# A change to a kernel

A Trainium2 kernel in raw Bass. Each change is traced through the code before it is run; then its result is given, and at the end why.

## The inputs

From the reference program:

~~~python
D_MODEL = 4096
BATCH = 1
SEQ = 256
DEPTH = 1
D_MIX = D_MODEL
MLSTM_WIDTH = D_MIX // 2
MLSTM_HEADS = 4
MLSTM_V_DIM = MLSTM_WIDTH // MLSTM_HEADS
MLSTM_QK_DIM = MLSTM_V_DIM // 2
MLSTM_QK_WIDTH = MLSTM_HEADS * MLSTM_QK_DIM
MLSTM_CHUNK = 64
CONV_WIDTH = 4
NSA_WIDTH = D_MIX - MLSTM_WIDTH
NSA_HEAD_DIM = 128
NSA_HEADS = NSA_WIDTH // NSA_HEAD_DIM
NSA_KV_GROUPS = 4
NSA_HPG = NSA_HEADS // NSA_KV_GROUPS
NSA_KV_WIDTH = NSA_KV_GROUPS * NSA_HEAD_DIM
CMP_BLOCK = 32
CMP_STRIDE = 16
SLC_BLOCK = 64
SLC_TOP_N = 16
WINDOW = 512
QUERY_BLOCK = 64
FORCE_BONUS = 1000.0
REL_BUCKETS = 32
REL_MAX_EXACT = REL_BUCKETS // 2
REL_MAX_DISTANCE = 1024
RMS_EPS = 1e-6
NEG_LOGIT = -1e30
SPLIT_SIZES = (
    MLSTM_QK_WIDTH, MLSTM_QK_WIDTH, MLSTM_WIDTH, MLSTM_WIDTH, MLSTM_WIDTH,
    MLSTM_HEADS, MLSTM_HEADS,
    NSA_WIDTH,
    NSA_KV_WIDTH, NSA_KV_WIDTH,
    NSA_KV_WIDTH, NSA_KV_WIDTH,
    NSA_KV_WIDTH, NSA_KV_WIDTH,
    3 * NSA_HEADS,
    NSA_WIDTH,
)
def setup_inputs(seed: int = 0) -> dict:
    key = jax.random.key(seed)
    ks = jax.random.split(key, 16)
    nrm = jax.random.normal
    f32 = jnp.float32
    return {
        "x": nrm(ks[0], (BATCH, SEQ, D_MODEL), f32),
        "norm_gain": 1.0 + 0.02 * nrm(ks[1], (D_MODEL,), f32),
        "w_in": nrm(ks[2], (D_MODEL, IN_COLS), f32) * D_MODEL ** -0.5,
        "w_conv": nrm(ks[3], (CONV_WIDTH, 2 * MLSTM_QK_WIDTH), f32) * CONV_WIDTH ** -0.5,
        "b_igate": 0.1 * nrm(ks[4], (MLSTM_HEADS,), f32),
        "b_fgate": 3.0 + 0.5 * nrm(ks[5], (MLSTM_HEADS,), f32),
        "mlstm_norm_gain": 1.0 + 0.02 * nrm(ks[6], (MLSTM_WIDTH,), f32),
        "cmp_k_pos": 0.1 * nrm(ks[7], (CMP_BLOCK, NSA_HEAD_DIM), f32),
        "cmp_k_w1": nrm(ks[8], (CMP_BLOCK, NSA_HEAD_DIM, NSA_HEAD_DIM), f32) * (CMP_BLOCK * NSA_HEAD_DIM) ** -0.5,
        "cmp_k_w2": nrm(ks[9], (NSA_HEAD_DIM, NSA_HEAD_DIM), f32) * NSA_HEAD_DIM ** -0.5,
        "cmp_v_pos": 0.1 * nrm(ks[10], (CMP_BLOCK, NSA_HEAD_DIM), f32),
        "cmp_v_w1": nrm(ks[11], (CMP_BLOCK, NSA_HEAD_DIM, NSA_HEAD_DIM), f32) * (CMP_BLOCK * NSA_HEAD_DIM) ** -0.5,
        "cmp_v_w2": nrm(ks[12], (NSA_HEAD_DIM, NSA_HEAD_DIM), f32) * NSA_HEAD_DIM ** -0.5,
        "rel_bias": 0.5 * nrm(ks[13], (REL_BUCKETS, NSA_HEADS), f32),
        "w_out": nrm(ks[14], (D_MIX, D_MODEL), f32) * D_MIX ** -0.5,
        "final_norm_gain": 1.0 + 0.02 * nrm(ks[15], (D_MODEL,), f32),
    }
def setup_inputs(seed=0):
    import zlib
    import numpy as np
    out = dict(_drawn_inputs(seed))
    spreads = {}
    factors = {'norm_gain': 3.787,
     'b_igate': 8.0,
     'mlstm_norm_gain': 7.184,
     'cmp_k_pos': 8.0,
     'cmp_k_w1': 2.716,
     'cmp_k_w2': 2.771,
     'cmp_v_pos': 5.289,
     'final_norm_gain': 2.826}
    for name, (base, spread) in spreads.items():
        noise = np.random.default_rng([zlib.crc32(name.encode()), seed]).standard_normal(out[name].shape)
        drawn = base * np.exp(spread * noise) if base else spread * noise
        out[name] = jnp.asarray(drawn.astype(out[name].dtype))
    for name, factor in factors.items():
        out[name] = (out[name] * factor).astype(out[name].dtype)
    return out
~~~

## The kernel

This version passes the check below. Parts that the changes do not touch are left out, as marked.

~~~python
import math
from contextlib import ExitStack
import numpy as np
import concourse.bass as bass
from concourse import mybir
F32 = mybir.dt.float32
F32R = mybir.dt.float32r
ALU = mybir.AluOpType
ACT = mybir.ActivationFunctionType
AX = mybir.AxisListType.X
P = 128
T = 256
TT = T // P
D = 4096
KT_IN = D // P
BW = 512
PAIRS = KT_IN // 2
RING = 4
LOADED = 32
LOOKAHEAD = 3
HEADS_M, QK_M, V_M = 4, 256, 512
GROUPS, HPG, DH = 4, 4, 128
HEADS_A = GROUPS * HPG
N_CMP, CMP_L, CMP_S = 15, 32, 16
BUCKETS = 32
EPS = 1e-6
NEG = -1e30
# ... lines 28 to 33 left out
N_IF, N_GATE = 2 * HEADS_M, 3 * HEADS_A
N_SMALL = N_IF + N_GATE
B_KV, B_Q0, B_NSA, B_MLSTM, B_OUT = 0, 6, 7, 15, 30
# ... lines 37 to 42 left out
def mixed_block():
    steps, extras = [], list(range(EXTRA))
    for c in range(PAIRS):
        if c % 2 == 1 or c >= 2 * SMALL_PAIRS:
            steps.append((extras.pop(0), None))
        steps.append((None, c))
# ... lines 49 to 65 stand in the diff
    def enter(self, i, per):
# ... lines 67 to 72 left out
        return v if self.i is None else self.i * self.per + v
# ... lines 74 to 80 stand in the diff
            return ctx.enter_context(nc.sbuf_tensor(name, [parts, cols], dt))
        def sem(name):
            return ctx.enter_context(nc.semaphore(name))
# ... lines 84 to 93 left out
        lhs_hi = sb("lhs_hi", KT_IN * T, F32R)[:, :].rearrange("p (k t) -> p k t", t=T)
# ... lines 95 to 104 left out
        lhs_lo = nc.alloc_sbuf_tensor_at("lhs_lo", [P, KT_IN * T], F32R, offset=lhs_lo_start)[
# ... lines 106 to 109 left out
        w_split = sb("w_split", 2 * RING * 2 * BW, F32R)[:, :].rearrange("p (s c) -> p s c", s=2)
        w_hi, w_lo = w_split[:, 0], w_split[:, 1]
# ... lines 112 to 124 stand in the diff
                for j, part in enumerate(("hi", "lo"))] for i, kind in enumerate("kv")]
# ... lines 126 to 129 left out
        Z = 32
        stage = at("stage", Z, TT * BW)[:, :].rearrange("p (a c) -> p a c", a=TT)
        ebuf = at("ebuf", Z + 4, TT * BW)[:, :].rearrange("p (a c) -> p a c", a=TT)
        gate_buf = at("gate_buf", Z + 8, TT * BW)[:, :].rearrange("p (a c) -> p a c", a=TT)
        toe = at("toe", Z + 12, HPG * T)
        v_split = at("v_split", Z + 16, 2 * 2 * TT * BW, F32R)[:, :].rearrange(
            "p (s j a c) -> p s j a c", s=2, j=2, a=TT)
        v_hi, v_lo = v_split[:, 0], v_split[:, 1]
# ... lines 138 to 149 stand in the diff
        conv_in = at("conv_in", Z + 16, 4 * PADT)[:, :].rearrange("p (c t) -> p c t", t=PADT)
# ... lines 151 to 168 left out
        hid_e = at("hid_e", Z + 40.5, 2 * 64)
# ... lines 170 to 180 stand in the diff
        w2, b_if = const["w2"], const["b_if"]
        bias_c = const["bias_c"].rearrange("p (a n h) -> p a n h", a=TT, h=HEADS_A)
# ... lines 183 to 201 left out
        acc = [[bank("acc_a0"), bank("acc_a1")], [bank("acc_b0"), bank("acc_b1")]]
# ... lines 203 to 208 stand in the diff
        half_in = sem("half_in")
# ... lines 210 to 212 left out
        consts_in = sem("consts_in")
# ... lines 214 to 223 left out
        pre_pe, pre_dve, pre_act, pre_pool = [sem(f"pre_{e}") for e in ("pe", "dve", "act", "pool")]
        ht_ready = sem("ht_ready")
        ht_hi = sem("ht_hi")
        ht_lo = sem("ht_lo")
# ... lines 228 to 233 left out
        s_ready = sem("s_ready")
# ... lines 235 to 238 left out
        pt_hi_done = sem("pt_hi_done")
        pt_lo_done = sem("pt_lo_done")
        o_ready = sem("o_ready")
        o_done = sem("o_done")
# ... lines 243 to 248 stand in the diff
        nm_done = sem("nm_done")
# ... lines 250 to 270 left out
        ym_done = sem("ym_done")
# ... lines 272 to 285 left out
        Y_COLS = D // 4
        LAST = (N_OUT - 1) * BW
        XC = 512
        T_CK, T_CV, T_SK, T_WK, T_AQ, T_MQK = 0, 1, 2, 3, 4, 8
# ... lines 290 to 295 left out
        def _(sp):
# ... lines 297 to 319 left out
            sp.dma_start(slot_of(0, 0, 1), w_all[0:P, 0:BW]).then_inc(half_in, 16)
# ... lines 321 to 331 left out
            fetch_xt(6)
# ... lines 333 to 338 stand in the diff
                fetch_x(i)
# ... lines 340 to 347 left out
            for t, done in enumerate((y0_done, y1_done)):
                for i in range(4):
                    cols = slice(i * Y_COLS, (i + 1) * Y_COLS)
                    sp.wait_ge(done, i + 1)
                    if (t, i) == (0, 3):
                        sp.wait_ge(y0_last, 1)
                    sp.dma_start(y_dram[:, t, cols], res[:, t, cols]).then_inc(stored, 16)
            sp.wait_ge(stored, 2 * 4 * 16)
        @block.tensor
        def _(pe):
            extra = 0
            def passes(dst, a, b, start, stop):
                pe.matmul(dst, a[0], b[0], start=start, stop=False)
                pe.matmul(dst, a[0], b[1], start=False, stop=False)
                return pe.matmul(dst, a[1], b[0], start=False, stop=stop)
            def two_products(dst, n, a, both, start, stop):
                pe.matmul(dst[:, 0:2 * n], a[0], both, start=start, stop=False)
                return pe.matmul(dst[:, 0:n], a[1], both[:, 0], start=False, stop=stop)
# ... lines 366 to 389 left out
            def transpose_stage(event, b):
                pe.wait_ge(acc0_free, b + 1)
                pe.wait_ge(acc1_free, b + 1)
                if not isinstance(event, int) or event > 0:
                    pe.wait_ge(tr_lo, event)
                for cc in range(4):
                    for t in range(TT):
                        o = (cc % 2) * T + t * P
                        last = pe.transpose((bv, bx)[cc // 2][:, o:o + P],
                                            stage[:, t, cc * P:(cc + 1) * P], ident)
                last.then_inc(tr_done, 1)
# ... lines 401 to 403 left out
            def early_pair(c):
# ... lines 405 to 427 left out
                pe.wait_ge(ht_hi, c)
# ... lines 429 to 431 left out
                pe.wait_ge(ht_lo, c + 1)
# ... lines 433 to 439 left out
                early_pair(c)
# ... lines 441 to 447 stand in the diff
                    for k in range(SMALL_K):
                        kk = i * SMALL_K + k
                        col = (q % RING) * 2 * BW + k * N_SMALL
# ... lines 451 to 455 left out
            def compressor_pair(q, j, i):
                for m in range(CMP_PL):
                    at_ = i * CMP_PL + m
                    cols = slice((q % RING) * 2 * BW, (q % RING + 1) * 2 * BW)
# ... lines 460 to 542 left out
            stream(5, 1, {1: [window_key_block]})
# ... lines 544 to 554 stand in the diff
                            for m in (k_hi, k_lo)]
                    passes(halves(bx)[:, :, 0:n], q, keys, True, True)
# ... lines 557 to 599 stand in the diff
                    last = pe.matmul((by, bz)[i // 4][:, (i % 4) * P:(i % 4 + 1) * P],
# ... lines 601 to 630 left out
            def head(h, blocks, last={}):
                pieces = head_pieces(h)
# ... lines 633 to 661 stand in the diff
                pair(B_OUT + 1, c, 1, ((acc0_free, B_OUT), (acc1_free, B_OUT)))
# ... lines 663 to 681 left out
        def _(act):
            chain = Count()
            extra = 0
            def link(ins):
                chain.n += 1
                ins.then_inc(act_chain, 1)
                act.wait_ge(act_chain, chain.value())
# ... lines 689 to 712 left out
            def transposed(event, dst):
                act.wait_ge(tr_done, event + 1)
                act.activation(dst(0), tiles(bv[:, :]), ACT.Copy)
                act.activation(dst(1), tiles(bx[:, :]), ACT.Copy).then_inc(tr_hi, 1)
            def staged_values(b, dst):
                act.wait_ge(acc1_free, b + 1)
                act.wait_ge(acc0_free, b + 1)
                act.activation(dst, stage[:, :, :], ACT.Copy).then_inc(v_split_hi, 1)
            act.wait_ge(warm_set, 1)
            act.activation(spare[:, 1:2], warm[:, 0:1].bitcast(F32), ACT.Copy)
            def first_hi(c):
# ... lines 724 to 726 left out
                for kk in (2 * c, 2 * c + 1):
                    last = act.activation(lhs_hi[:, kk, :], x_t[:, kk, :], ACT.Copy,
# ... lines 729 to 736 stand in the diff
                                          ACT.Copy, scale=gain_mix[:, kk:kk + 1])
                last.then_inc(ht_hi, 1)
            act.wait_ge(half_in, 16)
            act.activation(w_hi[:, 0:BW], w_raw[:, 0:BW], ACT.Copy).then_inc(half_hi, 1)
            act.wait_ge(w_loaded[0], LOADED)
            act.activation(w_hi[:, BW:2 * BW], w_raw[:, BW:2 * BW], ACT.Copy).then_inc(hi_done, 1)
# ... lines 743 to 746 left out
            for c in range(PAIRS):
# ... lines 748 to 750 left out
                if c >= PAIRS - 8:
                    i, t = divmod(c - (PAIRS - 8), 2)
                    act.wait_ge(x_in[2 * i], 16)
# ... lines 754 to 760 stand in the diff
            act.dma_start(toe[:, :], toe_bias[:, 0:HPG * T]).then_inc(toe_in, 16)
            def positions_hi():
                act.activation(cin[0][0][:, GROUPS * T:], pos_t[:, 0:CMP_L], ACT.Copy)
                act.activation(cin[1][0][:, GROUPS * T:], pos_t[:, CMP_L:2 * CMP_L], ACT.Copy
                               ).then_inc(pre_act, 1)
# ... lines 766 to 769 left out
            def small_exponentials():
                act.wait_ge(pre_dve, 4)
                act.activation(g_sig[:, :, :], small[:, :, N_IF:], ACT.Exp, scale=-1.0
                               ).then_inc(pre_act, 1)
                link(act.activation(log_f[:, :, :], f_abs[:, :, :], ACT.Exp, scale=-1.0))
                act.activation(log_f[:, :, :], log_f[:, :, :], ACT.Ln, bias=1.0
                               ).then_inc(pre_act, 1)
            def hidden_exponentials():
                act.wait_ge(pre_dve, 5)
                act.activation(hid_e[:, :], hid[:, :], ACT.Exp, scale=-1.0).then_inc(pre_act, 1)
# ... lines 780 to 786 stand in the diff
                               ).then_inc(pre_act, 1)
# ... lines 788 to 807 left out
            act.wait_ge(v_split_lo, 2)
# ... lines 809 to 815 stand in the diff
                        act.activation(halves(lg)[:, b, 0:n], halves(lg)[:, b, 0:n], ACT.Exp,
                                       bias=nmax[:, 1 + b:2 + b], accum_out=rsum[:, 1 + b:2 + b])
# ... lines 818 to 828 stand in the diff
                def gate_exp():
                    act.wait_ge(acc1_free, 2 * g + (B_NSA + 1))
                    act.wait_ge(acc0_free, 2 * g + (B_NSA + 1))
                    act.activation(ebuf[:, :, :], gate_buf[:, :, :], ACT.Exp, scale=-1.0
                                   ).then_inc(az_e, 1)
                def next_bias():
                    act.wait_ge(l_done, g * UNITS + UNITS)
                    act.dma_start(toe[:, :], toe_bias[:, bass.ds((g + 1) * HPG * T, HPG * T)]
                                  ).then_inc(toe_in, 16)
                entries = [(2, lambda: transposed(g + T_AQ, lambda i: q_hi[:, 2 * i:2 * i + 2, :])),
                           (16, take_gate), (17, gate_exp)]
                for u in range(UNITS):
# ... lines 841 to 846 stand in the diff
            def group(g, last=False):
                b, pieces = 2 * g + B_NSA, group_pieces(g, last)
                for n in range(2):
                    stream(b + n, {s - n * PAIRS: f for s, f in pieces.items()
                                   if n * PAIRS <= s < (n + 1) * PAIRS}, first=True)
                act.wait_ge(tr_done, g + (T_AQ + 1))
                take(b + 1, 0, stage[:, 0, :])
# ... lines 854 to 902 left out
            def head(h, blocks, last={}):
                b, pieces = 4 * h + B_MLSTM, head_pieces(h)
                pieces[3] = {1: [lambda: silu_gate(h)]}
                for c, late in last.items():
                    pieces[2].setdefault(c, []).extend(late)
                stage_free = ((tr_done, h + (T_MQK + 1)), (v_split_lo, h + 3), None,
                              (mz_done, h + 1))
                for n in range(blocks):
                    stream(b + n, pieces.get(n))
                    if stage_free[n] is not None:
                        act.wait_ge(*stage_free[n])
                    take(b + n, 1 - n % 2, stage[:, 0, :])
# ... lines 915 to 964 left out
        def _(dve):
            chain = Count()
            extra = 0
            def link(ins):
                chain.n += 1
                ins.then_inc(dve_chain, 1)
                dve.wait_ge(dve_chain, chain.value())
# ... lines 972 to 1006 left out
            def sigmoid(ready, buf, done, slots):
                flat_buf = flat(buf)
                def piece(i):
                    if i == 0:
                        dve.wait_ge(*ready)
                        link(dve.tensor_scalar(flat_buf, flat_buf, 1.0, None, ALU.add))
                    part = flat_buf[:, i * 256:(i + 1) * 256]
                    last = dve.reciprocal(part, part)
                    if i == 3:
                        last.then_inc(done, 1)
                return [(n, lambda i=i: piece(i)) for i, n in enumerate(slots)]
# ... lines 1018 to 1023 left out
            def first_lo(c):
                if c == 0:
                    dve.wait_ge(first_x_hi, 1)
                else:
                    dve.wait_ge(ht_hi, c)
                for kk in (2 * c, 2 * c + 1):
                    last = dve.scalar_tensor_tensor(
                        lhs_lo[:, kk, :], x_t[:, kk, :], gain_t[:, kk:kk + 1],
                        lhs_hi[:, kk, :].bitcast(F32), ALU.mult, ALU.subtract)
# ... lines 1033 to 1038 stand in the diff
                        lhs_lo[:, kk, :], (by, bz)[c % 2][:, k * T:(k + 1) * T],
                        gain_mix[:, kk:kk + 1], lhs_hi[:, kk, :].bitcast(F32), ALU.mult,
                        ALU.subtract)
                last.then_inc(ht_lo, 1)
# ... lines 1043 to 1049 left out
            dve.tensor_tensor(w_lo[:, 0:BW], w_raw[:, 0:BW], w_hi[:, 0:BW].bitcast(F32),
                              ALU.subtract).then_inc(half_lo, 1)
            dve.wait_ge(hi_done, 1)
            dve.tensor_tensor(w_lo[:, BW:2 * BW], w_raw[:, BW:2 * BW],
                              w_hi[:, BW:2 * BW].bitcast(F32), ALU.subtract).then_inc(lo_done, 1)
# ... lines 1055 to 1058 left out
            for c in range(PAIRS):
# ... lines 1060 to 1066 stand in the diff
            take(0, 0, stage[:, 1, :])
            def positions_lo():
                dve.wait_ge(pre_act, 2)
# ... lines 1070 to 1100 left out
            def hidden():
# ... lines 1102 to 1115 left out
                for j in range(2):
                    last = dve.tensor_scalar(hid[:, j * 64:(j + 1) * 64],
                                             hid[:, j * 64:(j + 1) * 64], hid_b[:, j:j + 1], None,
# ... lines 1119 to 1124 stand in the diff
                dve.scalar_tensor_tensor(log_f[:, :, :], small[:, :, HEADS_M:N_IF], 0.0,
# ... lines 1126 to 1129 left out
            def decay_columns():
                dve.wait_ge(pre_pe, 3)
                link(dve.tensor_copy(f_cum[:, :, :], bx[:, 0:8].rearrange("p (a h) -> p a h", a=TT)))
                dve.tensor_tensor(a_col[:, :, :], small[:, :, 0:HEADS_M], f_cum[:, :, :],
                                  ALU.subtract).then_inc(pre_dve, 1)
# ... lines 1135 to 1142 stand in the diff
                dve.tensor_tensor_scan(m_row[:, :], a_row[:, :], a_row[:, :], 0.0, ALU.max,
# ... lines 1144 to 1170 left out
            dve.wait_ge(v_split_lo, 2)
# ... lines 1172 to 1178 stand in the diff
                        dve.wait_ge(toe_in, g * 16 + 16)
                    dve.wait_ge(s_ready, g * UNITS + u + 1)
# ... lines 1181 to 1189 left out
                    link(dve.scalar_tensor_tensor(lg_c, by[:, NP16:NP16 + N_CMP], DH ** -0.5, lg_c,
                                                  ALU.mult, ALU.add))
# ... lines 1192 to 1205 stand in the diff
                    link(dve.reciprocal(coef[:, :], rsum[:, :]))
                    link(dve.tensor_tensor(coef[:, :], coef[:, :], flat(g_sig)[
                        :, bass.ds(3 * (g * HPG + hh) + t * N_GATE, 3)], ALU.mult))
                    for b in range(2):
                        dve.tensor_scalar(halves(lg)[:, b, 0:n], halves(lg)[:, b, 0:n],
                                          coef[:, 1 + b:2 + b], None, ALU.mult)
                    dve.scalar_tensor_tensor(lg[:, 512:512 + N_CMP], lg[:, 512:512 + N_CMP],
# ... lines 1213 to 1234 stand in the diff
            def group(g):
                b, pieces = 2 * g + B_NSA, group_pieces(g)
                for n in range(2):
                    stream(b + n, {s - n * PAIRS: f for s, f in pieces.items()
                                   if n * PAIRS <= s < (n + 1) * PAIRS}, first=True)
                dve.wait_ge(tr_done, g + (T_AQ + 1))
                take(b + 1, 0, stage[:, 1, :])
# ... lines 1242 to 1244 left out
            chain.leave(GROUPS - 1)
# ... lines 1246 to 1251 stand in the diff
                for i, bk in enumerate((by, bz)):
# ... lines 1253 to 1332 left out
            def head(h, blocks, last={}):
                b, pieces = 4 * h + B_MLSTM, head_pieces(h)
                for c, late in last.items():
                    pieces[2].setdefault(c, []).extend(late)
                pieces[3] = piece_map(*silu_gate(h), (8, lambda: head_output(h)))
                stage_free = ((tr_done, h + (T_MQK + 1)), (v_split_lo, h + 3), (mo_e, h + 1),
                              (mz_done, h + 1))
                for n in range(blocks):
                    stream(b + n, pieces.get(n))
                    dve.wait_ge(*stage_free[n])
                    take(b + n, 1 - n % 2, stage[:, 1, :])
# ... lines 1344 to 1398 left out
        def _(pool):
            chain = Count()
            def link(ins):
                chain.n += 1
                ins.then_inc(pool_chain, 1)
                pool.wait_ge(pool_chain, chain.value())
# ... lines 1405 to 1408 left out
            rsqrt_mean(rstd[:, :], ss[:, :], D, m_half[:, :]).then_inc(pre_pool, 1)
            pool.memset(gate_buf[:, 0, 0:1], 0.0).then_inc(az_free, 1)
# ... lines 1411 to 1413 left out
            def group(g):
# ... lines 1415 to 1424 stand in the diff
            def head(h):
                pool.wait_ge(conv_r, h + 1)
                pool.tensor_tensor(qk[:, :, :], qk[:, :, :], qk_sig, ALU.mult
                                   ).then_inc(qk_done, 1)
                pool.wait_ge(ssm_done, h + 1)
                link(pool.tensor_tensor(hr[:, :], ssm[:, :], eps_m[:, :], ALU.add))
                link(pool.tensor_tensor(hr[:, :], hr[:, :], inv_m[:, :], ALU.mult))
                pool.tensor_tensor(hr[:, :], hr[:, :], m_half[:, :], ALU.pow).then_inc(hr_done, 1)
                pool.wait_ge(mz_r, h + 1)
                pool.tensor_tensor(gate_buf[:, :, :], stage[:, :, :], ebuf[:, :, :], ALU.mult
                                   ).then_inc(mz_done, 1)
# ... lines 1436 to 1441 left out
            with pool.Fori(0, N_OUT - 1) as n:
                pool.wait_ge(sq_done, n + 1)
                for t in range(TT):
                    dst = res[:, t, bass.ds(n * BW, BW)]
                    last = pool.tensor_tensor(dst, dst, gain_f[:, bass.ds(n * BW, BW)], ALU.mult)
                last.then_inc(gained, 1)
            for t in range(TT):
# ... lines 1449 to 1455 stand in the diff
    exact = BUCKETS // 2
# ... lines 1457 to 1460 left out
def constants(mlstm_norm_gain, cmp_k_pos, cmp_v_pos, w_conv, cmp_k_w2, cmp_v_w2, b_igate, b_fgate,
              rel_bias):
    s, t = np.arange(P)[:, None], np.arange(P)[None, :]
    tri = (s <= t).astype(np.float32)
# ... lines 1465 to 1468 left out
    bias_c = np.where((dist >= 0)[:, :, None], rel_bias[buckets(dist)], np.float32(NEG))
    found = dict(
        ident=np.eye(P, dtype=np.float32), tri=tri,
        diag_mask=np.where(tri > 0, np.float32(0), np.float32(NEG)),
        cmp_01=by_token((dist >= 0).astype(np.float32)),
        gain_mix=np.concatenate([np.ones((P, KT_IN // 2), np.float32),
                                 mlstm_norm_gain.reshape(KT_IN // 2, P).T], axis=1),
        pos=np.concatenate([cmp_k_pos.T, cmp_v_pos.T], axis=1),
        conv=w_conv.reshape(4, 16, P).transpose(2, 1, 0).reshape(P, 64),
# ... lines 1478 to 1485 stand in the diff
    return toe.transpose(0, 2, 1).reshape(P, HEADS_A * T).astype(np.float32)
def weight_stream(w_in, w_out, cmp_k_w1, cmp_v_w1):
    def block(w, col, order=range(PAIRS)):
# ... lines 1489 to 1492 left out
    def extra(i):
        found = np.zeros((P, 2 * BW), w_in.dtype)
# ... lines 1495 to 1514 left out
        for col in (C_MV, C_MO, C_MZ):
# ... lines 1516 to 1519 left out
def kernel(x, norm_gain, w_in, w_conv, b_igate, b_fgate, mlstm_norm_gain,
# ... lines 1521 to 1524 left out
    (x, norm_gain, w_conv, b_igate, b_fgate, mlstm_norm_gain, cmp_k_pos, cmp_v_pos, cmp_k_w2,
# ... lines 1526 to 1538 stand in the diff
    for name, a in arrays.items():
        a = np.ascontiguousarray(a)
        feed[f"in_{name}"] = a
        args.append(nc.dram_tensor(f"in_{name}", a.shape, mybir.dt.from_np(a.dtype),
# ... lines 1543 to 1547 left out
~~~

## The check

Each version is built for the chip and then run in the instruction-level simulator with its race detector on. The run must end, and the outputs must be finite and agree with the reference within bounds. A version can fail by a data race, a semaphore race, a deadlock, NaN or inf, wrong values, a read of memory that it has not written, or a refusal by the build. The simulator fills memory that was never written with NaN and refuses most reads of bytes that still belong to an earlier tile. The race detector takes semaphore waits and drains, with what follows from them, as order. Queue order serves between TensorE's matmuls and transposes, except in the row-tile case below; on another engine it does not order a compute instruction's write after an earlier compute instruction's read, whatever the distance. It also counts as data races, when nothing orders them, two engines on one PSUM bank and 32-partition quadrant, reads included; two matmuls from different row tiles of one tiling mode into one bank and quadrant; and two Pool instructions in which different Q7 cores both read or both write the same 16 partitions, the cores being counted from each operand's start partition. A wait on an engine's compute instruction covers its earlier compute instructions. Most reads of SBUF or PSUM bytes last written under another tensor's name are refused, padding included.

## Change 1, to the kernel above

~~~diff
--- before.py
+++ after.py
@@ -49,17 +49,25 @@
     assert not extras
     return [(MIXED * PAIRS + j, *step) for j, step in enumerate(steps)]
 UNIT0, UNIT_STEP, UNITS = 3, 3, HPG * TT
+GATE_T = 30
 TOE = 383
 NP16 = 16
 CHUNKS = T // CMP_S
 CIN = GROUPS * T + CMP_L
 ROWS = CIN // CMP_S
 MIX_EARLY, MIX_LATE = PAIRS - 2, 11
+MIX_M = PAIRS // 2
 WARM = 8
 XT_CHUNKS = ((0, 2), (2, 4), (4, 6), (6, 8), (8, 12), (12, 16), (16, 24), (24, 32))
-CONST_COLS = (("ident", P), ("tri", P), ("diag_mask", P), ("cmp_01", TT * N_CMP),
-              ("gain_mix", KT_IN), ("pos", 2 * CMP_L), ("conv", 16 * 4), ("w2", 2 * P),
-              ("b_if", N_IF), ("bias_c", TT * N_CMP * HEADS_A))
+EARLY_COLS = (("tri", P), ("pos", 2 * CMP_L), ("w2", 2 * P), ("b_if", N_IF))
+CONST_COLS = (("ident", P), ("diag_mask", P), ("cmp_01", TT * N_CMP), ("gain_mix", KT_IN),
+              ("conv", 16 * 4), ("bias_c", TT * N_CMP * HEADS_A))
+UNIT_ORDER = [(hh, 1) for hh in range(HPG)] + [(hh, 0) for hh in range(HPG)]
+BATCHES = ((1, (0, 1), 1), (1, (2, 3), 3), (0, (0, 1, 2, 3), 7))
+STACK = 32
+STACKED = 2 * STACK + N_CMP
+def batch_of(u):
+    return next(j for j, (_, _, last) in enumerate(BATCHES) if u <= last)
 class Count:
     def __init__(self):
         self.base, self.n, self.i, self.per = 0, 0, None, 0
@@ -74,7 +82,7 @@
 def flat(ap):
     return ap.rearrange("p a b -> p (a b)")
 def hybrid_layer(nc, x, x_cols_first, w_all, final_norm_gain,
-                 consts, toe_bias, out):
+                 consts, early_consts, toe_bias, out):
     ctx = ExitStack()
     with ctx:
         def sb(name, cols, dt=F32, parts=P):
@@ -112,13 +120,13 @@
         w_raw = sb("w_raw", RING * 2 * BW)
         KIB = 1024
         arena_start = (nc.sbuf_base + 31) // 32 * 32
-        sb("arena", (32 * KIB + 55552) // 4)
+        sb("arena", (32 + 56) * KIB // 4 + KIB // 16)
         def at(name, kib, cols, dt=F32, parts=P):
             return nc.alloc_sbuf_tensor_at(name, [parts, cols], dt,
                                            offset=arena_start + int(kib * KIB))
         wide = at("wide", 0, TT * D)
         x_nat = wide[:, :].rearrange("p (a d) -> p a d", a=TT)
-        mix_a = wide[:, 0:D].rearrange("p (a c) -> p a c", a=TT)
+        mix_t = wide[:, 0:D].rearrange("p (k t) -> p k t", t=T)
         mix_m = wide[:, D:2 * D].rearrange("p (a c) -> p a c", a=TT)
         res = x_nat
         cin = [[at(f"cmp_{kind}_{part}", (2 * i + j) * 5.5, CIN, F32R)[:, :]
@@ -138,12 +146,9 @@
         q_hi, q_lo = [at(n, Z + 32 + 4 * i, HPG * T, F32R)[:, :].rearrange(
             "p (h t) -> p h t", t=T) for i, n in enumerate(("q_hi", "q_lo"))]
         lgs = [at(f"lg{i}", Z + 40 + 2.0625 * i, 512 + NP16) for i in range(2)]
-        pt_hi, pt_lo = [at(n, Z + 44.25 + 2 * i, 512, F32R) for i, n in enumerate(("pt_hi", "pt_lo"))]
-        pct_hi, pct_lo = [at(n, Z + 48.25 + 0.5 * i, P, F32R)
-                          for i, n in enumerate(("pct_hi", "pct_lo"))]
-        vc_split = at("vc_split", Z + 49.25, 2 * GROUPS * P, F32R)[:, :].rearrange(
-            "p (s c) -> p s c", s=2)
-        vc_hi, vc_lo = vc_split[:, 0], vc_split[:, 1]
+        vc = at("vc", Z + 44.25, GROUPS * P, F32R)
+        pct = at("pct", Z + 46.25, HPG * P, F32R)
+        pt_hi, pt_lo = [at(n, Z + 48.25 + 4 * i, 1024, F32R) for i, n in enumerate(("pt_hi", "pt_lo"))]
         hm = at("hm", Z + 12, TT * BW)[:, :].rearrange("p (a c) -> p a c", a=TT)
         m_wide = at("m_wide", Z + 12, 8 * P)[:, :].rearrange("p (i m) -> p i m", m=P)
         PADT = T + 3
@@ -170,11 +175,13 @@
         a_row = at("a_row", Z + 41, T, parts=4)
         m_row = at("m_row", Z + 42, T, parts=4)
         c128 = sb("c128", consts.shape[1])
+        c_early = at("c_early", Z + 16, early_consts.shape[1])
         const = {}
-        o = 0
-        for name, n in CONST_COLS:
-            const[name] = c128[:, o:o + n]
-            o += n
+        for tile, columns in ((c128, CONST_COLS), (c_early, EARLY_COLS)):
+            o = 0
+            for name, n in columns:
+                const[name] = tile[:, o:o + n]
+                o += n
         ident, tri, diag_mask = const["ident"], const["tri"], const["diag_mask"]
         cmp_01 = const["cmp_01"].rearrange("p (a n) -> p a n", a=TT)
         gain_mix, pos_t, conv_w = const["gain_mix"], const["pos"], const["conv"]
@@ -203,6 +210,15 @@
         bx, by, bz, bv = bank("bank_x"), bank("bank_y"), bank("bank_z"), bank("bank_v")
         def halves(t):
             return t[:, 0:512].rearrange("p (b s) -> p b s", b=2)
+        def transposed_tiles(u):
+            _, t = UNIT_ORDER[u]
+            if t:
+                return bz[:, :].rearrange("p (q c) -> p q c", c=P)
+            return halves(bz)[:, :, 0:P]
+        def in_batch(m, u):
+            hh, _ = UNIT_ORDER[u]
+            heads = BATCHES[batch_of(u)][1]
+            return m[:, :].rearrange("p (q h c) -> p q h c", h=len(heads), c=P)[:, :, hh - heads[0], :]
         x_in = [sem(f"x_in{i}") for i in range(8)]
         xt_in = [sem(f"xt_in{i}") for i in range(len(XT_CHUNKS))]
         first_x_hi = sem("first_x_hi")
@@ -243,6 +259,8 @@
         az_e = sem("az_e")
         az_r = sem("az_r")
         az_mul = sem("az_mul")
+        gt_ready = sem("gt_ready")
+        gt_done = sem("gt_done")
         az_free = sem("az_free")
         m_spread = sem("m_spread")
         nm_ready = sem("nm_ready")
@@ -333,6 +351,7 @@
             fetch_first(5, 6)
             fetch_xt(7)
             fetch_first(7)
+            sp.dma_start(c_early[:, :], early_consts).then_inc(consts_in, 16)
             sp.dma_start(c128[:, :], consts).then_inc(consts_in, 16)
             for i in range(8):
                 fetch_first(8 + i)
@@ -441,7 +460,7 @@
             for c in range(LOOKAHEAD, PAIRS):
                 pe.wait_ge(ht_lo, c + 1)
                 pair(0, c, 0)
-            pe.wait_ge(consts_in, 16)
+            pe.wait_ge(consts_in, 32)
             stream(1, 1, {6: [lambda: transpose_stage(T_CK, 0)]})
             def small_pair(q, i):
                 for t in range(TT):
@@ -544,11 +563,13 @@
             stream(B_Q0, 0)
             def group_pieces(g):
                 def logits(u):
-                    hh, t = divmod(u, TT)
+                    hh, t = UNIT_ORDER[u]
                     n = P * (t + 1)
                     q = [m[:, hh, t * P:(t + 1) * P] for m in (q_hi, q_lo)]
                     if u == 0:
                         pe.wait_ge(tr_lo, g + (T_AQ + 1))
+                        if g:
+                            pe.wait_ge(gt_done, g)
                     else:
                         pe.wait_ge(l_done, g * UNITS + u)
                     keys = [m.rearrange("p j g t -> p j (g t)")[:, :, bass.ds(g * T, n)]
@@ -557,43 +578,54 @@
                     two_products(by[:, :], NP16, q, kc_split[:, :, bass.ds(g * NP16, NP16)],
                                  True, True).then_inc(s_ready, 1)
                 def weights_t(u):
-                    t = u % TT
+                    _, t = UNIT_ORDER[u]
                     lg = lgs[u % 2]
                     pe.wait_ge(p_done, g * UNITS + u + 1)
+                    if u:
+                        pe.wait_ge(pt_lo_done, g * UNITS + u)
                     for b in range(2):
                         for s in range(t + 1):
                             pe.transpose(bz[:, (2 * b + s) * P:(2 * b + s + 1) * P],
                                          halves(lg)[:, b, s * P:(s + 1) * P], ident)
-                    if u:
-                        pe.wait_ge(o_done, g * UNITS + u)
-                    pe.transpose(bv[0:N_CMP, 2 * P:3 * P], lg[:, 512:512 + N_CMP],
+                    pe.transpose(by[0:N_CMP, P:2 * P], lg[:, 512:512 + N_CMP],
                                  ident).then_inc(pt_ready, 1)
-                def values(u):
-                    t = u % TT
-                    pe.wait_ge(pt_lo_done, g * UNITS + u + 1)
-                    for b in range(2):
-                        for s in range(t + 1):
-                            cols = slice((2 * b + s) * P, (2 * b + s + 1) * P)
-                            two_products(bv[:, :], P, (pt_hi[:, cols], pt_lo[:, cols]),
-                                         v_split[:, :, b, s, bass.ds(g * P, P)],
-                                         b == 0 and s == 0, False)
-                    two_products(bv[:, :], P, (pct_hi[0:N_CMP, :], pct_lo[0:N_CMP, :]),
-                                 vc_split[0:N_CMP, :, bass.ds(g * P, P)],
-                                 False, True).then_inc(o_ready, 1)
+                def values(j):
+                    t, heads, last_unit = BATCHES[j]
+                    n = len(heads) * P
+                    pe.wait_ge(pt_lo_done, g * UNITS + last_unit + 1)
+                    if j:
+                        pe.wait_ge(o_done, g * len(BATCHES) + j)
+                    tiles = [(b, s) for b in range(2) for s in range(t + 1)]
+                    for i, (b, s) in enumerate(tiles):
+                        passes(bv[:, 0:n], [m[:, b, s, bass.ds(g * P, P)] for m in (v_hi, v_lo)],
+                               [m[:, i * n:(i + 1) * n] for m in (pt_hi, pt_lo)], i == 0, False)
+                    pe.matmul(bv[:, 0:n], vc[0:STACKED, bass.ds(g * P, P)],
+                              pct[0:STACKED, heads[0] * P:heads[0] * P + n], start=False,
+                              stop=True).then_inc(o_ready, 1)
+                def gate_t():
+                    pe.wait_ge(az_mul, g + 1)
+                    pe.wait_ge(pt_lo_done, g * UNITS + UNITS)
+                    for hh in range(HPG):
+                        for t in range(TT):
+                            o = (hh % 2) * T + t * P
+                            last = pe.transpose((bz, by)[hh // 2][:, o:o + P],
+                                                gate_buf[:, t, hh * P:(hh + 1) * P], ident)
+                    last.then_inc(gt_ready, 1)
                 entries = [(1, lambda: transpose_stage(g + T_AQ, 2 * g + B_Q0))]
                 for u in range(UNITS):
-                    s = UNIT0 + UNIT_STEP * u
-                    entries += [(s + 3, lambda u=u: weights_t(u)), (s + 4, lambda u=u: values(u))]
+                    entries.append((UNIT0 + UNIT_STEP * u + 3, lambda u=u: weights_t(u)))
+                for j, (_, _, u) in enumerate(BATCHES):
+                    entries.append((UNIT0 + UNIT_STEP * u + 4, lambda j=j: values(j)))
                 entries += [(UNIT0 + UNIT_STEP * u, lambda u=u: logits(u)) for u in range(UNITS)]
+                entries.append((GATE_T, gate_t))
                 return piece_map(*entries)
             def group(g):
                 b, pieces = 2 * g + B_NSA, group_pieces(g)
                 for n in range(2):
                     stream(b + n, 1 - n, {s - n * PAIRS: f for s, f in pieces.items()
                                           if n * PAIRS <= s < (n + 1) * PAIRS})
-            with pe.Fori(0, GROUPS - 1) as g:
+            for g in range(GROUPS):
                 group(g)
-            group(GROUPS - 1)
             def spread_m():
                 pe.wait_ge(m_spread, 1)
                 for i in range(HEADS_M * TT):
@@ -633,29 +665,25 @@
                 pieces[2] = last
                 for n in range(blocks):
                     stream(4 * h + B_MLSTM + n, 1 - n % 2, pieces.get(n))
-            def mix_t(c):
-                if c == 0:
+            def mix_columns(c):
+                if c == MIX_M:
                     pe.wait_ge(hm_done, HEADS_M)
-                if c < PAIRS // 2:
-                    src, col = mix_a, c * 2 * P
-                    pe.wait_ge(az_free, GROUPS + 1)
                 else:
-                    src, col = mix_m, (c - PAIRS // 2) * 2 * P
-                    pe.wait_ge(ym_done, (c - PAIRS // 2) // 2 + 1)
-                if c >= 2:
                     pe.wait_ge(ht_lo, PAIRS + c - 1)
+                col = (c - MIX_M) * 2 * P
+                pe.wait_ge(ym_done, (c - MIX_M) // 2 + 1)
                 for k in range(2):
                     for t in range(TT):
                         last = pe.transpose((by, bz)[c % 2][:, k * T + t * P:k * T + (t + 1) * P],
-                                            src[:, t, col + k * P:col + (k + 1) * P], ident)
+                                            mix_m[:, t, col + k * P:col + (k + 1) * P], ident)
                 last.then_inc(ht_ready, 1)
             spread_m()
             with pe.Fori(0, HEADS_M - 1) as h:
                 head(h, 4)
-            head(HEADS_M - 1, 3, {c + 2: [lambda c=c: mix_t(c)] for c in range(MIX_EARLY)})
+            head(HEADS_M - 1, 3, {c + 2: [lambda c=c: mix_columns(c)] for c in range(MIX_M, MIX_EARLY)})
             for c in range(PAIRS):
                 if MIX_LATE <= c < MIX_LATE + PAIRS - MIX_EARLY:
-                    mix_t(MIX_EARLY + c - MIX_LATE)
+                    mix_columns(MIX_EARLY + c - MIX_LATE)
                 pe.wait_ge(ht_lo, PAIRS + c + 1)
                 pair(B_OUT, c, 0, ((acc0_free, B_OUT - 1), (acc1_free, B_OUT - 1)))
             for c in range(PAIRS):
@@ -729,8 +757,13 @@
                                           scale=gain_t[:, kk:kk + 1])
                 last.then_inc(ht_hi, 1)
             def mix_hi(c):
-                act.wait_ge(ht_ready, c + 1)
                 act.wait_ge(pe_used, (B_OUT - 1) * PAIRS + (EXTRA + 1) + c)
+                if c < MIX_M:
+                    act.wait_ge(az_free, GROUPS + 1)
+                    act.activation(lhs_hi[:, 2 * c:2 * c + 2, :], mix_t[:, 2 * c:2 * c + 2, :],
+                                   ACT.Copy).then_inc(ht_hi, 1)
+                    return
+                act.wait_ge(ht_ready, c - MIX_M + 1)
                 for k in range(2):
                     kk = 2 * c + k
                     last = act.activation(lhs_hi[:, kk, :], (by, bz)[c % 2][:, k * T:(k + 1) * T],
@@ -754,7 +787,7 @@
                     act.wait_ge(x_in[2 * i + 1], 16)
                     link(act.activation(junk[:, :], x_nat[:, t, i * 1024:(i + 1) * 1024],
                                         ACT.Square, accum_out=ss8[:, t, i:i + 1]))
-            act.wait_ge(consts_in, 16)
+            act.wait_ge(consts_in, 32)
             act.activation(spare[:, 2:3], gain_t[:, 0:1], ACT.Copy).then_inc(pre_act, 1)
             act.wait_ge(pre_pool, 1)
             take(0, 0, stage[:, 0, :])
@@ -780,7 +813,8 @@
             def compressed_hi():
                 act.wait_ge(pre_pe, 2)
                 act.activation(kc_hi[:, :], by[:, 0:GROUPS * NP16], ACT.Copy)
-                act.activation(vc_hi[0:N_CMP, :], bz[0:N_CMP, :], ACT.Copy).then_inc(pre_act, 1)
+                act.activation(vc[STACK:STACK + N_CMP, :], bz[0:N_CMP, :], ACT.Copy)
+                act.activation(vc[0:N_CMP, :], bz[0:N_CMP, :], ACT.Copy).then_inc(pre_act, 1)
             def e_neg_m_exp():
                 act.wait_ge(pre_dve, 10)
                 act.activation(e_neg_m[:, :, :], e_neg_m[:, :, :], ACT.Exp, scale=-1.0
@@ -809,7 +843,7 @@
             take(B_Q0, 0, stage[:, 0, :])
             def group_pieces(g, last):
                 def exponentials(u):
-                    n = P * (u % TT + 1)
+                    n = P * (UNIT_ORDER[u][1] + 1)
                     lg = lgs[u % 2]
                     act.wait_ge(l_done, g * UNITS + u + 1)
                     for b in range(2):
@@ -818,11 +852,29 @@
                     act.activation(lg[:, 512:512 + N_CMP], lg[:, 512:512 + N_CMP], ACT.Exp,
                                    bias=nmax[:, 0:1], accum_out=rsum[:, 0:1]).then_inc(e_done, 1)
                 def weights_hi(u):
-                    n = P * (u % TT + 1)
+                    hh, _ = UNIT_ORDER[u]
+                    j = batch_of(u)
                     act.wait_ge(pt_ready, g * UNITS + u + 1)
-                    act.activation(halves(pt_hi)[:, :, 0:n], halves(bz)[:, :, 0:n], ACT.Copy)
-                    act.activation(pct_hi[0:N_CMP, :], bv[0:N_CMP, 2 * P:3 * P],
-                                   ACT.Copy).then_inc(pt_hi_done, 1)
+                    if j:
+                        act.wait_ge(o_ready, g * len(BATCHES) + j)
+                    act.activation(in_batch(pt_hi, u), transposed_tiles(u), ACT.Copy)
+                    for o in (2 * STACK, 0):
+                        last = act.activation(pct[o:o + N_CMP, hh * P:(hh + 1) * P],
+                                              by[0:N_CMP, P:2 * P], ACT.Copy)
+                    last.then_inc(pt_hi_done, 1)
+                def outputs(j):
+                    t, heads, _ = BATCHES[j]
+                    n = len(heads)
+                    act.wait_ge(o_ready, g * len(BATCHES) + j + 1)
+                    act.activation(mix_t[:, bass.ds(g * HPG + heads[0], n), t * P:(t + 1) * P],
+                                   bv[:, 0:n * P].rearrange("p (h t) -> p h t", t=P),
+                                   ACT.Copy).then_inc(o_done, 1)
+                def gate_columns():
+                    act.wait_ge(gt_ready, g + 1)
+                    by_tile = ebuf[:, :, :].rearrange("p a c -> p (a c)")
+                    for i, bk in enumerate((bz, by)):
+                        last = act.activation(by_tile[:, i * 512:(i + 1) * 512], bk[:, :], ACT.Copy)
+                    last.then_inc(gt_done, 1)
                 def take_gate():
                     act.wait_ge(az_free, g + 1)
                     take(2 * g + B_NSA, 1, gate_buf[:, 0, :])
@@ -841,6 +893,9 @@
                     s = UNIT0 + UNIT_STEP * u
                     entries += [(s + 1, lambda u=u: exponentials(u)),
                                 (s + 3, lambda u=u: weights_hi(u))]
+                for j, (_, _, u) in enumerate(BATCHES):
+                    entries.append((UNIT0 + UNIT_STEP * u + 5, lambda j=j: outputs(j)))
+                entries.append((GATE_T + 1, gate_columns))
                 if not last:
                     entries.append((28, next_bias))
                 return piece_map(*entries)
@@ -1033,6 +1088,12 @@
                 last.then_inc(ht_lo, 1)
             def mix_lo(c):
                 dve.wait_ge(ht_hi, PAIRS + c)
+                if c < MIX_M:
+                    pair = slice(2 * c, 2 * c + 2)
+                    dve.tensor_tensor(lhs_lo[:, pair, :], mix_t[:, pair, :],
+                                      lhs_hi[:, pair, :].bitcast(F32), ALU.subtract
+                                      ).then_inc(ht_lo, 1)
+                    return
                 for k in range(2):
                     kk = 2 * c + k
                     last = dve.scalar_tensor_tensor(
@@ -1060,7 +1121,7 @@
                 if c + 3 < PAIRS:
                     first_lo(c + 3)
                 slot(0, c)
-            dve.wait_ge(consts_in, 16)
+            dve.wait_ge(consts_in, 32)
             dve.wait_ge(pre_act, 1)
             dve.tensor_reduce(ss[:, :], ss8[:, :, :], AX, ALU.add).then_inc(pre_dve, 1)
             dve.wait_ge(pre_pool, 1)
@@ -1119,6 +1180,8 @@
                                              ALU.add)
                 last.then_inc(pre_dve, 1)
             def sigmoids():
+                for m in (vc, pct):
+                    link(dve.memset(m[0:STACKED, :].bitcast(F32), 0.0))
                 dve.wait_ge(pre_act, 5)
                 link(dve.tensor_scalar(hid_e[:, :], hid_e[:, :], 1.0, None, ALU.add))
                 dve.reciprocal(hid_e[:, :], hid_e[:, :]).then_inc(pre_dve, 1)
@@ -1135,8 +1198,8 @@
                 dve.wait_ge(pre_act, 6)
                 dve.tensor_tensor(kc_lo[:, :], by[:, 0:GROUPS * NP16], kc_hi[:, :].bitcast(F32),
                                   ALU.subtract)
-                link(dve.tensor_tensor(vc_lo[0:N_CMP, :], bz[0:N_CMP, :],
-                                       vc_hi[0:N_CMP, :].bitcast(F32), ALU.subtract))
+                link(dve.tensor_tensor(vc[2 * STACK:STACKED, :], bz[0:N_CMP, :],
+                                       vc[0:N_CMP, :].bitcast(F32), ALU.subtract))
             def running_maximum():
                 dve.wait_ge(pre_pe, 4)
                 link(dve.tensor_copy(a_row[:, :], bx[0:4, 128:128 + T]))
@@ -1172,7 +1235,7 @@
             take(B_Q0, 0, stage[:, 1, :])
             def group_pieces(g):
                 def logits(u):
-                    hh, t = divmod(u, TT)
+                    hh, t = UNIT_ORDER[u]
                     n = P * (t + 1)
                     lg = lgs[u % 2]
                     if u == 0:
@@ -1192,14 +1255,8 @@
                     dve.tensor_reduce(nmax[:, 1:3], halves(lg)[:, :, 0:n], AX, ALU.max, negate=True)
                     dve.tensor_reduce(nmax[:, 0:1], lg[:, 512:512 + N_CMP], AX, ALU.max,
                                       negate=True).then_inc(l_done, 1)
-                def outputs(u):
-                    hh, t = divmod(u, TT)
-                    dve.wait_ge(o_ready, g * UNITS + u + 1)
-                    out_ = mix_a[:, t, bass.ds(g * BW + hh * P, P)]
-                    link(dve.tensor_copy(out_, bv[:, 0:P]))
-                    dve.tensor_tensor(out_, out_, bv[:, P:2 * P], ALU.add).then_inc(o_done, 1)
                 def weights(u):
-                    hh, t = divmod(u, TT)
+                    hh, t = UNIT_ORDER[u]
                     n = P * (t + 1)
                     lg = lgs[u % 2]
                     dve.wait_ge(e_done, g * UNITS + u + 1)
@@ -1213,22 +1270,23 @@
                                              coef[:, 0:1], cmp_01[:, t, :], ALU.mult, ALU.mult
                                              ).then_inc(p_done, 1)
                 def weights_lo(u):
-                    n = P * (u % TT + 1)
+                    hh, _ = UNIT_ORDER[u]
+                    cols = slice(hh * P, (hh + 1) * P)
                     dve.wait_ge(pt_hi_done, g * UNITS + u + 1)
-                    dve.tensor_tensor(halves(pt_lo)[:, :, 0:n], halves(bz)[:, :, 0:n],
-                                      halves(pt_hi)[:, :, 0:n].bitcast(F32), ALU.subtract)
-                    dve.tensor_tensor(pct_lo[0:N_CMP, :], bv[0:N_CMP, 2 * P:3 * P],
-                                      pct_hi[0:N_CMP, :].bitcast(F32), ALU.subtract
+                    dve.tensor_tensor(in_batch(pt_lo, u), transposed_tiles(u),
+                                      in_batch(pt_hi, u).bitcast(F32), ALU.subtract)
+                    dve.tensor_tensor(pct[STACK:STACK + N_CMP, cols], by[0:N_CMP, P:2 * P],
+                                      pct[0:N_CMP, cols].bitcast(F32), ALU.subtract
                                       ).then_inc(pt_lo_done, 1)
                 def take_gate():
                     dve.wait_ge(az_free, g + 1)
                     take(2 * g + B_NSA, 1, gate_buf[:, 1, :])
                 entries = [(2, lambda: transposed(g + T_AQ, *two((q_hi, q_lo), lambda m: m))),
                            (16, take_gate)]
-                gate = sigmoid((az_e, g + 1), ebuf, az_r, (19, 22, 25, 28))
+                gate = sigmoid((az_e, g + 1), ebuf, az_r, (18, 20, 22, 24))
                 for u in range(UNITS):
                     s = UNIT0 + UNIT_STEP * u
-                    entries += [(s + 5, lambda u=u: outputs(u)), (s + 2, lambda u=u: weights(u)),
+                    entries += [(s + 2, lambda u=u: weights(u)),
                                 (s + 3, lambda u=u: weights_lo(u))]
                 entries += [(UNIT0 + UNIT_STEP * u, lambda u=u: logits(u)) for u in range(UNITS)]
                 return piece_map(*entries, *gate)
@@ -1246,6 +1304,7 @@
             group(GROUPS - 1)
             dve.tensor_copy(m_wide, flat(m_neg).unsqueeze(2)
                             .broadcast_to([P, HEADS_M * TT, P])).then_inc(m_spread, 1)
+            dve.wait_ge(o_ready, GROUPS * len(BATCHES))
             link(dve.memset(conv_in[:, :, 0:3], 0.0))
             def stabilisers():
                 dve.wait_ge(nm_ready, 1)
@@ -1415,10 +1474,11 @@
                 pool.wait_ge(az_r, g + 1)
                 pool.tensor_tensor(gate_buf[:, :, :], gate_buf[:, :, :], ebuf[:, :, :], ALU.mult
                                    ).then_inc(az_mul, 1)
-                pool.wait_ge(az_mul, g + 1)
-                pool.wait_ge(o_done, g * UNITS + UNITS)
-                dst = mix_a[:, :, bass.ds(g * BW, BW)]
-                pool.tensor_tensor(dst, dst, gate_buf[:, :, :], ALU.mult).then_inc(az_free, 1)
+                pool.wait_ge(gt_done, g + 1)
+                pool.wait_ge(o_done, (g + 1) * len(BATCHES))
+                dst = mix_t[:, bass.ds(g * HPG, HPG), :]
+                pool.tensor_tensor(dst, dst, ebuf[:, :, :].rearrange("p a c -> p (a c)").rearrange(
+                    "p (h t) -> p h t", t=T), ALU.mult).then_inc(az_free, 1)
             with pool.Fori(0, GROUPS - 1) as g:
                 group(g)
             group(GROUPS - 1)
@@ -1449,7 +1509,7 @@
                 pool.wait_ge(ssf_sum, t + 1)
                 rsqrt_mean(fr[:, t:t + 1], ss[:, t:t + 1], D, m_half[:, t:t + 1]
                            ).then_inc(fr_done, 1)
-GROUP_LINKS = 5 * UNITS + 1
+GROUP_LINKS = 4 * UNITS + 1
 HEAD_LINKS = 1 + 3 + 1 + 4 + 1 + 1
 def buckets(dist):
     n = np.maximum(dist, 0)
@@ -1478,8 +1538,9 @@
         w2=np.concatenate([cmp_k_w2, cmp_v_w2], axis=1),
         b_if=np.broadcast_to(np.concatenate([b_igate, b_fgate]), (P, N_IF)),
         bias_c=by_token(bias_c))
-    assert all(found[name].shape == (P, n) for name, n in CONST_COLS)
-    return np.concatenate([found[name] for name, _ in CONST_COLS], axis=1).astype(np.float32)
+    assert all(found[name].shape == (P, n) for name, n in CONST_COLS + EARLY_COLS)
+    return [np.concatenate([found[name] for name, _ in columns], axis=1).astype(np.float32)
+            for columns in (CONST_COLS, EARLY_COLS)]
 def key_bias(rel_bias):
     dist = T - P + np.arange(P)[:, None] - np.arange(T)[None, :]
     toe = np.where((dist >= 0)[:, :, None], rel_bias[buckets(dist)], np.float32(NEG))
@@ -1526,13 +1587,14 @@
      cmp_v_w2, rel_bias) = map(np.asarray, (
          x, norm_gain, w_conv, b_igate, b_fgate, mlstm_norm_gain, cmp_k_pos, cmp_v_pos, cmp_k_w2,
          cmp_v_w2, rel_bias))
+    kept, early = constants(mlstm_norm_gain, cmp_k_pos, cmp_v_pos, w_conv, cmp_k_w2, cmp_v_w2,
+                            b_igate, b_fgate, rel_bias)
     arrays = dict(
         x=x, x_cols_first=np.concatenate(
             [norm_gain.reshape(KT_IN, P).T,
              x[0].T.reshape(KT_IN, P, T).transpose(1, 0, 2).reshape(P, KT_IN * T)], axis=1),
         w_all=weight_stream(*map(np.asarray, (w_in, w_out, cmp_k_w1, cmp_v_w1))), final_norm_gain=final_norm_gain,
-        consts=constants(mlstm_norm_gain, cmp_k_pos, cmp_v_pos, w_conv, cmp_k_w2, cmp_v_w2,
-                         b_igate, b_fgate, rel_bias),
+        consts=kept, early_consts=early,
         toe_bias=key_bias(rel_bias))
     nc = bacc.Bacc("TRN2", target_bir_lowering=False, num_devices=1)
     feed, args = {}, []
~~~

### Trace

1. The hunks, in order.
- Constants: `GATE_T = 30`, `MIX_M = 8`, split constant lists, `UNIT_ORDER`, `BATCHES`, `STACKED = 79`.
- Arena resized; `mix_a` becomes `mix_t` `[p, k, t]`; `vc`, `pct`, `pt_hi`, `pt_lo` placed at Z+44.25, 46.25, 48.25, 52.25; `c_early` at Z+16.
- Helpers `transposed_tiles`, `in_batch`; semaphores `gt_ready`, `gt_done`.
- SP: a second DMA on `consts_in`; PE, ACT and DVE wait for 32.
- PE: `logits` reordered; the compressed transpose of `weights_t` moves from `bv` to `by`; batched `values(j)` into `bv`; `gate_t` into `bz`, `by`; group loop unrolled; `mix_columns` for c ≥ 8.
- ACT: `mix_hi` reads `mix_t`; `vc` stacked; `weights_hi`, `outputs`, `gate_columns`.
- DVE: `mix_lo`; memsets of `vc`, `pct`; `outputs` removed; sigmoid slots 18 to 24; a wait on `o_ready`.
- Pool: waits on `gt_done`, `o_done`; multiplies `mix_t` by `ebuf`.
- `GROUP_LINKS`; host returns two arrays.

2. Space. The arena was 32768 + 55552 = 88320 bytes and is now (22528 + 64) × 4 = 90368. `pt_lo` ends at (32 + 52.25 + 4) × 1024 = 90368, so it fits exactly. `c128` loses 128 + 64 + 256 + 8 = 456 columns, 1824 bytes. The net growth is 224 bytes; several allocations are left out, so the total cannot be formed.

3. `consts_in`. Two DMAs share it. Can a wait pass on a mix of increments? All three printed waits ask for 32, the full sum, which needs both to have landed.

4. `c_early` lies over the first 1824 bytes of `v_split` and `conv_in`. Does a read of `tri`, `w2`, `pos` or `b_if` follow the first `staged_values`? Those schedule lines are left out.

5. Bank `by` in group 0. With s = 3 + 3u, `weights_t(u)` sits at s + 3 and `logits(u + 1)` at 3 + 3(u + 1), the same step. The list receives the `weights_t` entries first and `entries += [(UNIT0 + UNIT_STEP * u, lambda u=u: logits(u)) ...]` after them. The body of `piece_map` is left out; the printed order is taken.
- Step 6, PE: `weights_t(0)` waits `p_done >= 1` and ends with `pe.transpose(by[0:N_CMP, P:2 * P], ...).then_inc(pt_ready, 1)`.
- Step 6, ACT: `weights_hi(0)` waits `pt_ready >= 1` and reads `by[0:N_CMP, P:2 * P]` twice, quadrant 0, then increments `pt_hi_done`.
- Step 6, DVE: `weights_lo(0)` waits `pt_hi_done >= 1` and reads the same region.
- Step 6, PE next: `logits(1)` waits `pe.wait_ge(l_done, g * UNITS + u)`, that is `l_done >= 1`, then `two_products(by[:, :], NP16, ...)` writes columns 0 to 31 on all 128 partitions.

Is that write ordered with the two reads? `l_done = 1` comes from DVE's `logits(0)` at step 3, before either read. The `pt_lo_done` wait in `weights_t(u)` asks for unit u − 1, and is skipped at u = 0. The readers wait on `pt_ready` and `pt_hi_done`, never on the `s_ready` of `logits(1)`. No wait stands between them in either direction. The columns are disjoint, but the Trainium skill, "PSUM — Partial Sum Buffer", states that two engines on one bank and quadrant collide even at different addresses, and the check counts this as a data race. Before the change these reads were on `bv`, which `logits` does not write. The pattern repeats at step 15 (u = 3, `l_done >= 4`) and step 24 (u = 6, `l_done >= 7`); u = 7 has no following `logits`.

6. The other direction on `by`. `weights_t(1)` at step 9 writes it after `p_done >= 2`, which DVE raises after its `logits(1)` read, and after `pt_lo_done >= 1`. That side is ordered.

7. Shapes of the batches. j = 0: t = 1, n = 256, four tiles, columns 0 to 1023; `in_batch` gives q = 4, h = 2, matching the four tiles of `bz`. j = 2: t = 0, n = 512, two tiles; `in_batch` gives q = 2, h = 4, matching `halves(bz)[:, :, 0:P]`. An output of 512 fp32 fills one bank. The stacked product pairs `vc` rows 0, 32, 64 (hi, hi, lo) with `pct` rows 0, 32, 64 (hi, lo, hi): the three usual terms, gaps zeroed by the memsets. The first matmul has `start` through `i == 0`.

8. Reuse of `pt_hi`, `pt_lo`, `pct`. `values(0)` at step 10 reads them; `weights_hi(2)` at step 12 waits `o_ready >= 1`. `weights_hi(4)` waits `o_ready >= 2`. For g = 1, u = 0, `pt_ready >= 9` is raised by a PE instruction after `values(2)` of group 0, and the wait covers it. DVE's writes follow through `pt_hi_done`.

9. Bank `bv`. `values(1)` waits `o_done >= 1`, `values(2)` waits `o_done >= 2`. `values(0)` of g = 1 waits `pt_lo_done >= 10`, which follows ACT's `weights_hi`, queued after `outputs(2)` at step 29. The removed DVE `outputs` carried `o_ready` waits; `dve.wait_ge(o_ready, 12)` replaces them before `conv_in` overwrites `v_split`.

10. Gate path. `az_r` at step 24, then Pool's `az_mul`; `gate_t` at step 30 waits `az_mul` and `pt_lo_done >= 8`. `gate_columns` overwrites `ebuf` after `gt_ready`, hence after Pool's read. The next `logits(0)` waits `gt_done >= g`. Pool waits `gt_done` and `o_done >= 3(g + 1)`. No cycle appears. After group 3, `spread_m` writes `by`, `bz` behind `m_spread`, and no printed wait ties it to `gt_done >= 4`; the stream's waits are left out, so this is a possible later conflict only.

11. Legality. `dve.memset(m[0:STACKED, :].bitcast(F32), 0.0)` writes fp32 into float32r tiles that a matmul reads; the Trainium skill does not say whether the build accepts this. The DVE subtractions with outputs at partitions 32 and 64 have one PSUM and one SBUF input. The order of the memsets against `compressed_hi` runs through `pre_dve` and `pre_pe` lines that are left out.

12. Counts. The removed `outputs` held one `link` per unit: 5 × 8 + 1 becomes 4 × 8 + 1, as written. `ht_ready` counts from c = 8, and `c - MIX_M + 1` gives 1 there and 8 at c = 15. `mix_columns(10)` reuses `by` after `ht_lo >= 25`, the end of `mix_lo(8)`. `mix_hi` for c < 8 waits `az_free >= 5`.

13. Weighing. The conflict of step 5 is unordered on every schedule under the printed entry order and arises at step 6 of group 0, ahead of the possible one in step 10. A build refusal from step 2 or 11 would come earlier, but no printed line establishes one. The forecast is a data race on bank `by`, quadrant 0, between the matmul of `logits(1)` and the reads in `weights_hi(0)` and `weights_lo(0)`.

Verdict before the run: it fails with a data race (chance of passing: 10 in 100).

### Result

The version failed with a data race.

~~~text
PsumBankConflict: PSUM bank conflict (core 0): Activation READ(bank_y) and the earlier PE WRITE(bank_y) both use PSUM bank 5, partitions 0-31, and nothing orders them: the earlier instruction is PE instruction #1719 and engine Activation is only synchronized with PE instructions through #1714.
Prior Instruction I-2341 :  PE Matmult out=[dt.float32@bank_y_set:[[512, 128], [1, 16]]] in=[dt.float32r@kc_split_set:[[128, 128], [1, 16]], dt.float32r@q_lo_64_set+384:[[1024, 128], [1, 128]]] start_tensor_calc=False stop_tensor_calc=True tile_size=(128, 128) tile_position=(0, 0)  update:S[s_ready]++1
Current Instruction I-8234 : ACT Activation out=[dt.float32r@pct_68_set+32768:[[512, 15], [1, 128]]] in=[dt.float32@bank_y_set+128:[[512, 15], [1, 128]], 0, 1, 0] func=ActivationFunctionType.Copy 
~~~

## Trying a fix

Step 5 found this fault. PE #1719 is the last matmul of `logits(1)` in `by`; ACT's read for `pct` at offset 32768, partition 64, is in `weights_hi(0)`, synchronized only through #1714, the `pt_ready` transpose. `logits` needs a wait on `pt_lo_done`; `spread_m` gets one on `gt_done` for step 10's doubt.

~~~diff
--- before.py
+++ after.py
@@ -573,4 +573,5 @@
                     else:
                         pe.wait_ge(l_done, g * UNITS + u)
+                        pe.wait_ge(pt_lo_done, g * UNITS + u)
                     keys = [m.rearrange("p j g t -> p j (g t)")[:, :, bass.ds(g * T, n)]
                             for m in (k_hi, k_lo)]
@@ -629,4 +630,5 @@
             def spread_m():
                 pe.wait_ge(m_spread, 1)
+                pe.wait_ge(gt_done, GROUPS)
                 for i in range(HEADS_M * TT):
                     last = pe.matmul((by, bz)[i // 4][:, (i % 4) * P:(i % 4 + 1) * P],
~~~

`pt_lo_done` follows `pt_hi_done`, so one wait covers both engines' reads of `by`. DVE queues `weights_lo(u)` ahead of `logits(u + 1)` at the shared step, so no cycle shows, given the printed entry order. ACT raises the fourth `gt_done` without needing `spread_m`. The remaining risks are faults hidden so far: the `c_early` overlay, or a later write of `ebuf` against Pool's new read. They weigh less than the closed fault. Chance of passing: 72 in 100.

The patched version passed the check.

The run confirms that both waits together clear the check; the patched version was not run on a chip. The `pt_lo_done` wait cures the fault. It orders more than the fault needs: `passes` into `bx` also waits, though a wait just before `two_products` would have covered `by`. The older `pt_lo_done` wait in `weights_t` becomes redundant. The `gt_done` wait rests on step 10's doubt over left-out lines; no run tested it alone, so its need is unproven.

## Why change 1 failed

The rule comes from the check and the Trainium skill, "PSUM — Partial Sum Buffer": two engines on one bank and quadrant need ordering even at disjoint columns. Before change 1 the compressed transpose and both of its reads were on `bv`, which `logits` does not write. By that page an overlap on a chip raises `PSUM_COLLISION` and can return wrong data (not run).

The trace in hindsight. The forecast was right: step 5 decided it, with the reported bank and quadrant. Step 5 assumed the order inside the left-out `piece_map`; the message agrees with it, the `pt_ready` transpose preceding the reported matmul. Its list of repeats is incomplete: in the printed entry order the same pattern stands at every u from 0 to 6, at steps 6, 9, 12, 15, 18, 21 and 24 of each group. The runs settle steps 2 and 11 as far as the build goes: it accepted the space and the memsets. Steps 4, 10 and 11 also rested on left-out lines. The passing run reported nothing at steps 4 and 11; step 10's doubt about `spread_m` stays undecided, because the patched version adds a wait there. Step 9 closed `bv` for `values(0)` of g = 1 through a wait on a later ACT instruction, which the check accepts as covering the earlier `outputs(2)`, but it passed over `transpose_stage`, which also writes `bv`; the patch leaves that write's waits alone, and the patched version passed.

To carry over. When a change moves a PSUM result to another bank, list every access to that bank and quadrant by another engine than that of the moved write or of one of its reads, and find the semaphore wait or drain that orders each such pair, in one direction or the other; reads count as well as writes, and disjoint columns in the same bank and quadrant give no protection.
